# A change to a kernel

A Trainium2 kernel in raw Bass. Each change is traced through the code before it is run; then its result is given, and at the end why.

## The inputs

From the reference program:

~~~python
D_MODEL = 1024
BATCH = 1
SEQ = 512
DEPTH = 2
DEC_BATCH = 8
DEC_SEQ = 4
PAST_LEN = 2048
PAGE_SIZE = 128
N_MIXERS = 2
N_LRU_LAYERS = (DEPTH + 1) // 2
N_SWA_LAYERS = DEPTH // 2
D_RNN = D_MODEL
LRU_BLOCKS = 8
LRU_BLOCK = D_RNN // LRU_BLOCKS
CONV_W = 4
LRU_C = 8.0
N_HEADS = 16
HEAD_DIM = 64
N_KV_HEADS = 2
GROUP = N_HEADS // N_KV_HEADS
WINDOW = 128
BLK = WINDOW
QKV_DIM = (N_HEADS + 2 * N_KV_HEADS) * HEAD_DIM
D_FF = 4 * D_MODEL
ALPHA = (2.0 * DEPTH) ** 0.25
BETA = (8.0 * DEPTH) ** -0.25
LN_EPS = 1e-5
kernel_name = 'hybrid_rglru_swa_sink_decoder_step'
~~~

The reference program's inputs, by name, type and shape:

~~~text
x_prompt: float32 [1, 512, 1024]
x_sample: float32 [8, 4, 1024]
state_lru_h: float32 [1, 8, 1024]
state_lru_conv: float32 [1, 8, 3, 1024]
cache_swa_k: float32 [1, 8, 128, 2, 64]
cache_swa_v: float32 [1, 8, 128, 2, 64]
lru_w_x: float32 [1, 1024, 1024]
lru_b_x: float32 [1, 1024]
lru_w_y: float32 [1, 1024, 1024]
lru_b_y: float32 [1, 1024]
lru_conv_w: float32 [1, 4, 1024]
lru_conv_b: float32 [1, 1024]
lru_w_ga: float32 [1, 8, 128, 128]
lru_b_ga: float32 [1, 8, 128]
lru_w_gi: float32 [1, 8, 128, 128]
lru_b_gi: float32 [1, 8, 128]
lru_lam: float32 [1, 1024]
lru_w_out: float32 [1, 1024, 1024]
lru_b_out: float32 [1, 1024]
swa_w_qkv: float32 [1, 1024, 1280]
swa_b_qkv: float32 [1, 1280]
swa_sinks: float32 [1, 16]
swa_w_o: float32 [1, 1024, 1024]
swa_b_o: float32 [1, 1024]
mlp_w_up: float32 [2, 1024, 4096]
mlp_w_down: float32 [2, 4096, 1024]
ln1_g: float32 [2, 1024]
ln1_b: float32 [2, 1024]
ln2_g: float32 [2, 1024]
ln2_b: float32 [2, 1024]
~~~

## The kernel

This version passes the check below. Parts that the changes do not touch are left out, as marked.

~~~python
import numpy as np
import concourse.bass as bass
from concourse import mybir
from contextlib import ExitStack
F32 = mybir.dt.float32
F32R = mybir.dt.float32r
ALU = mybir.AluOpType
ACT = mybir.ActivationFunctionType
AX = mybir.AxisListType
D = 1024
SEQ, DEC_B, DEC_T = 512, 8, 4
NS = DEC_B * DEC_T
TOK = SEQ + NS
KT = D // 128
# ... lines 15 to 23 left out
HALF = [(0, 256), (256, TOK - 256)]
HW = TOK - 256
# ... lines 26 to 36 left out
def tile_pos(L, h, m):
    return 16 * L + 8 * h + m
TILES = (0, 1, 2, 4, 5, 6, 3, 7, 8, 12, 9, 16, 13, 10, 14, 11, 15)
DEC = TILES.index(16)
# ... lines 41 to 45 left out
BANKS = 8
def build(nc, xp_t, xs_t, vec, w_y, w_x, w_ga, w_gi, w_out, w_qkv, w_o, w_up, w_down,
          ck_t, cache_k, cache_v, y_t, small, k_p, v_p, k_s, v_s):
    ctx = ExitStack()
    with ctx:
        top = [nc.sbuf_base]
        def place(name, shape, dt, at=None):
            size = int(np.prod(shape[1:])) * 4
            if at is None:
                at = (top[0] + 31) // 32 * 32
                top[0] = at + size
            t = nc.alloc_sbuf_tensor_at(name, shape, dt, offset=at)
            t_at[name] = at
            return t
        t_at = {}
# ... lines 61 to 74 left out
        ones = place("ones", [128, 128], F32)
# ... lines 76 to 82 left out
        th_g = place("th_g", [128, 2, HW], F32)
        decay = place("decay", [128, 2, HW], F32)
        u = place("u", [128, 2, 3 + 256], F32)
        us = place("us", [128, 2, DEC_B, 3 + DEC_T], F32)
# ... lines 87 to 92 stand in the diff
        msq = place("msq", [128, HW], F32, t_at["decay"])
        relu = place("relu", [128, 2, HW], F32, t_at["xc_even"])
        h_sq = place("h_sq", [128, 2, HW], F32, t_at["th_g"])
# ... lines 96 to 98 left out
        h22 = place("h22", [128, 2, HW], F32, t_at["decay"])
# ... lines 100 to 132 left out
        bank = ctx.enter_context(nc.psum_tensor("bank", [128, BANKS, 512], F32))
        def sem(name):
            return ctx.enter_context(nc.semaphore(name))
        s_vec = sem("vec_loaded")
        s_xa = [sem(f"x_half_a_loaded_{k}") for k in range(4)]
        s_xb = sem("x_half_b_loaded")
        s_arrived = [sem(f"slab_arrived_{i}") for i in range(STAGES)]
        s_whi, s_wlo = sem("slab_hi_done"), sem("slab_lo_done")
        s_unit = sem("unit_done")
        s_evA, s_evV = sem("read_by_scalar"), sem("read_by_vector")
        s_xhi, s_xlo, s_res0 = sem("x_hi_done"), sem("x_lo_done"), sem("residual_ready")
        s_const = sem("constants_ready")
        s_sp, s_spe = sem("softplus_in"), sem("softplus_exp")
        s_dv = sem("derived_ready")
        s_halo, s_conv = sem("halo_ready"), sem("conv_done")
        s_xchi, s_xclo = sem("xc_hi_done"), sem("xc_lo_done")
        s_root, s_gated = sem("root_ready"), sem("gated_ready")
        s_scan, s_p = sem("scan_done"), sem("product_ready")
# ... lines 151 to 156 stand in the diff
        s_hhi, s_hsq, s_hlo = sem("hidden_hi"), sem("hidden_sq"), sem("hidden_lo")
        s_tsum = sem("weight_sum_ready")
        s_ssum = sem("token_sum_ready")
        s_scaled = sem("residual_scaled")
        s_shi, s_slo = sem("token_sum_hi_done"), sem("token_sum_lo_done")
        s_cache = sem("cache_loaded")
        s_tok = sem("token_major_transposed")
        s_tokc = sem("token_major_copied")
        s_sc, s_sm, s_max = sem("scores_done"), sem("scores_masked"), sem("max_ready")
        s_exp, s_den, s_nrm = sem("exp_done"), sem("denominators_ready"), sem("probs_normed")
        s_pt, s_pt_read = sem("probs_transposed"), sem("probs_t_copied")
        s_pv, s_ohi, s_olo = sem("values_done"), sem("mixed_hi"), sem("mixed_lo")
        s_rows, s_rowsc = sem("decode_rows_done"), sem("decode_rows_copied")
        s_fin, s_finsq, s_finvar = sem("final_sums_done"), sem("final_mean_squared"), sem("final_variance_ready")
        s_finstd, s_diag, s_finroot = sem("final_deviation_ready"), sem("diagonal_ready"), sem("final_root_spread")
        s_yfin = sem("y_out_vector")
        s_out, s_kept, s_kv_kept = sem("trunk_written"), sem("states_written"), sem("new_keys_values_written")
        s_seqA, s_seqV, s_seqP = sem("scalar_order"), sem("vector_order"), sem("pool_order")
        block = ctx.enter_context(nc.Block())
        def psum(l, c, p, t):
            n = chunk_unit(l, c, {P1: 6, P6: 6, P7: 6, P4: 6, P5: 4, P3: 4, P2: 2}[p])
            return bank[:, (n + t) % BANKS, :]
# ... lines 179 to 182 left out
        mark = {}
        special = {}
        def plan(name, who, banks=()):
            mark[name] = len(reader)
# ... lines 187 to 189 left out
        def bank_of(n):
            return special[n] if n in special else n % BANKS
# ... lines 192 to 201 left out
        def plan_tiles(name, L, banks=()):
            plan((name, L, 0), "V" * 8, banks)
            plan((name, L, 1, 0), "V" * ahead(L))
            plan(("ln", L, 0), "AV")
            plan((name, L, 1, 1), "V" * (8 - ahead(L)))
        def plan_mlp(l):
            plan(("ln", 2 * l, 1), "AV")
# ... lines 209 to 211 left out
            plan(("ln", 2 * l + 1, 0), "AV")
            plan(("last_rest", l), "A" * 3 + "V" * 8)
        def chunk_unit(l, c, at):
            if c == 0:
                return mark[("first", l)] + at
            if c < CHUNKS - 1:
                return mark[("loop", l)] + 32 * (c - 1) + at
            return mark[("last", l)] + at if at < 13 else mark[("last_rest", l)] + at - 13
# ... lines 220 to 228 left out
        def unit_of(name, L, h, m):
            if name == "down":
                return down_unit(L // 2, CHUNKS - 1, h, m)
            if h == 0:
                return mark[(name, L, 0)] + m
            return mark[(name, L, 1, 0)] + m if m < ahead(L) else mark[(name, L, 1, 1)] + m - ahead(L)
        plan_tiles("o", 0)
        plan_mlp(0)
        plan(("ln", 1, 1), "AV")
        plan(("qkv", 0, 0), "AAAA")
        plan(("qkv", 1, 0), "AAAA")
        ab = [(mark[("qkv", 0, 0)] + k) % BANKS for k in range(BANKS)]
# ... lines 241 to 245 left out
        plan(("qkv", 2, 1), "AA", FILL[0:2])
        def qkv_unit(g, h, t):
            return mark[("qkv", 1, 1, 2)] + t - 2 if (g, h) == (1, 1) and t >= 2 else mark[("qkv", g, h)] + t
# ... lines 249 to 254 stand in the diff
        uv = [w_up[l].rearrange("(k p) c -> p k c", p=128) for l in range(2)]
        dwv = [w_down[l].rearrange("(k p) c -> p k c", p=128) for l in range(2)]
        def quad(view, g, j):
# ... lines 258 to 284 left out
        def plan_mlp_jobs(l):
# ... lines 286 to 289 left out
            for c in range(1, CHUNKS - 1):
                ring[0] = w0 + 8 * c
                b = [arrive() for _ in range(4)]
                d = [arrive() for _ in range(4)]
# ... lines 294 to 324 left out
        for p in range(4):
            frees(("pair", p), mark[("y", 2 * p + 1)] + 2)
# ... lines 327 to 365 left out
        def _(sp):
# ... lines 367 to 372 left out
            def load(j, src):
                if emptied[j] is not None:
                    sp.wait_ge(s_wlo, emptied[j] + 1)
# ... lines 376 to 382 left out
            def load_down(l, c, i=0):
                for k, emptier in enumerate((T2, T3, T4, B22)):
                    sp.wait_ge(s_wlo, i * SPLITS + (split_no(l, c, emptier) + 1))
# ... lines 386 to 389 left out
            def load_blocks(l, c, i=0, freed=None):
                for b in range(4):
                    sp.wait_ge(s_wlo, i * SPLITS + freed[b])
# ... lines 393 to 423 left out
            for p in range(4):
# ... lines 425 to 432 left out
                sp.wait_ge(s_wlo, emptied[j] + 1)
# ... lines 434 to 478 left out
        def _(act):
# ... lines 480 to 485 left out
            def split(js):
                for j in js:
                    hi, _, raw = split_targets(j)
                    kind, w = jobs[j]
                    act.wait_ge(s_arrived[where[j][0]], where[j][1])
                    if kind == "w" and w >= SLOTS:
                        act.wait_ge(s_unit, free_at[w - SLOTS])
                    if kind == "g" and j >= 14:
                        act.wait_ge(s_unit, mark[("gate", 2 * ((j - 4) // 5) - 3)] + 4)
                    A(hi, raw, ACT.Copy).then_inc(s_whi, 1)
            def split_in(l, c, k, freed, i=0):
                j = split_no(l, c, k)
                hi, _, raw = split_targets(j)
                if k in SUMS:
                    act.wait_ge(s_tsum, i * 4 + (4 * ((CHUNKS - 2) * l + c - 1) + SUMS.index(k) + 1))
                else:
                    act.wait_ge(s_arrived[where[j][0]], i * 32 + where[j][1])
                act.wait_ge(s_unit, i * 32 + freed)
                A(hi, raw, ACT.Copy).then_inc(s_whi, 1)
            def unit(n):
                act.wait_ge(s_unit, n + 1)
# ... lines 507 to 550 left out
            def chain_root(s, last):
                _, n = HALF[s % 2]
                act.wait_ge(s_seqA, last)
                A(th_r[:, :, :n], th_r[:, :, :n], ACT.Sqrt).then_inc(s_root, 1)
            def chain_hi(s):
                p, (c0, n) = s // 2, HALF[s % 2]
                act.wait_ge(s_p, s + 1)
                A(m_hi[:, 2 * p:2 * p + 2, c0:c0 + n], z[:, s % 2, :, :n], ACT.Copy).then_inc(s_phi, 1)
# ... lines 559 to 566 left out
            def gelu(s, t):
                p, (_, n) = s // 2, HALF[s % 2]
                A(z[:, s % 2, t, :n], unit(mark[("y", s)] + t)[:, :n], ACT.Gelu_apprx_tanh,
                  bias=V("b_y", 2 * p + t)).then_inc(s_evA, 1)
            def gelu_in(t):
                A(z[:, 1, t, :], unit(mark[("y", 7)] + t)[:, :HW], ACT.Identity, bias=V("b_y", 6 + t))\
                    .then_inc(s_evA, 1)
            for s in range(8):
                h, (_, n) = s % 2, HALF[s % 2]
# ... lines 576 to 602 left out
                if s >= 1:
                    act.wait_ge(s_unit, mark[("gate", s - 1)] + 4)
                A(xc_hi[:, :, :n], xc[s % 2][:, :, :n], ACT.Copy).then_inc(s_xchi, 1)
# ... lines 606 to 621 left out
            def square(L, h, m):
                c0, n = HALF[h]
                pos = tile_pos(L, h, m)
                act.wait_ge(s_evV, read_by(unit_of("down" if L % 2 else "o", L, h, m) + 1, "V"))
                if pos >= 2:
                    act.wait_ge(s_s2, pos - 1)
# ... lines 628 to 631 left out
            act.wait_ge(s_evA, read_by(mark[("y", 7)] + 2, "A"))
# ... lines 633 to 636 left out
            def norm_stats(L, h):
                _, n = HALF[h]
                m0 = mark[("ln", L, h)]
                idx = 2 * L + h
                if idx:
                    act.wait_ge(s_xhat, 4 * idx)
# ... lines 643 to 648 stand in the diff
                for k in range(KT):
                    act.wait_ge(s_xhat, 4 * idx + k // 2 + 1)
                    g, b = V("ln_g", L * KT + k), V("ln_b", L * KT + k)
# ... lines 652 to 659 left out
            def tiles(L, early, late):
# ... lines 661 to 664 left out
                for m in range(4 if L == 0 else KT, KT):
                    split(early[m:m + 1])
# ... lines 667 to 676 left out
            def up(l, q, c=0, i=0):
# ... lines 678 to 680 left out
                act.wait_ge(s_unit, i * 24 + (n0 + 1))
                act.wait_ge(s_hsq, i * 8 + (t0 + 1))
                A(relu[:, q % 2, :n], bank[:, n0 % BANKS, :n], ACT.Relu).then_inc(s_evA, 1)
                act.wait_ge(s_evA, i * 8 + read_by(n0 + 1, "A"))
                A(m_hi[:, q % 4, c0:c0 + n], relu[:, q % 2, :n], ACT.Square).then_inc(s_hhi, 1)
            def token_sum(l, n, hi, raw):
                act.wait_ge(s_ssum, 4 * l + n)
                A(hi, raw, ACT.Copy).then_inc(s_shi, 1)
            def keep(l, c, i, p, t, dst):
                n0 = chunk_unit(l, c, p + t)
                act.wait_ge(s_unit, i * 32 + (n0 + 1))
                A(dst, psum(l, c, p, t)[:, 0:dst.shape[1]], ACT.Copy).then_inc(s_evA, 1)
            def hidden(l, c, i, n, t, h, ready):
                c0, w = HALF[h]
                act.wait_ge(*ready)
                A(m_hi[:, t:t + 2, c0:c0 + w], (h11, h12, h21, h22)[n][:, :, 0:w], ACT.Copy).then_inc(s_hhi, 2)
            def chunk(l, c, i=0):
# ... lines 698 to 723 left out
                act.wait_ge(s_unit, i * 32 + product_done(l, c, P4))
                b0 = chunk_unit(l, c, 6) % BANKS
# ... lines 726 to 733 left out
            def scale_residual(l, h):
                c0, n = HALF[h]
                if h == 0:
                    act.wait_ge(s_ylo, 8 * 4 * l + 8)
                else:
                    act.wait_ge(s_ssum, 4 * l + 3)
                for t in range(4):
                    a = acc[:, 2 * t:2 * t + 2, c0:c0 + n]
                    A(a, a, ACT.Copy, scale=ALPHA).then_inc(s_scaled, 1)
            def mlp(l):
# ... lines 744 to 770 left out
                split(range(j7, j7 + 4))
                for q in range(4):
                    for k in ((0, 1), (2,), (3,), ())[q]:
                        split([j7 + 4 + k])
# ... lines 775 to 780 stand in the diff
                up(l, 6, CHUNKS - 1)
                gj = job_at[("qkv", 0)][0]
                def beside(t):
                    if t == 1:
# ... lines 785 to 797 left out
            def qkv(g, h, ts=range(4)):
                c0, n = HALF[h]
                for t in ts:
# ... lines 801 to 805 left out
                    else:
                        bq = dv[:, 4, i - 2:i - 1]
                        if h == 1:
                            ordered(A(q_s[:, :, i - 2, :], src[:, 256:n].rearrange("p (b t) -> p b t", t=DEC_T),
                                      ACT.Identity, bias=bq, scale=HD ** -0.5))
# ... lines 811 to 817 stand in the diff
            norm_apply(1, 1, lambda t: qkv(1, 0, [t]))
            def exponentials(o):
                w = step_width(TILES[o])
                act.wait_ge(s_max, o + 1)
# ... lines 822 to 825 left out
            def take_transposes(o):
# ... lines 827 to 829 left out
                ins = A(probs_t[:, o % 2, 0, :], bank[:, TRANS[0], :], ACT.Copy)
                if step_width(TILES[o]) > WIN:
                    ordered(ins)
                    rows = NS if TILES[o] == 16 else 128
                    ins = A(probs_t[0:rows, o % 2, 1, :], bank[0:rows, TRANS[1], :], ACT.Copy)
                ins.then_inc(s_pt_read, 1)
            def take_mixed(o):
                act.wait_ge(s_pv, o + 1)
                dst, src = mixed(o, x_hi)
                A(dst, src, ACT.Copy).then_inc(s_ohi, 1)
# ... lines 840 to 854 left out
            A(v_tok[:, :, :], bank[:, FILL[0], :].rearrange("p (n d) -> p n d", n=NB), ACT.Copy).then_inc(s_tokc, 1)
            act.wait_ge(s_tok, 2)
            A(k_tok[:, :], bank[:, FILL[1], 0:128], ACT.Copy).then_inc(s_tokc, 1)
            A(kv_new[:, :, :], bank[0:NS, FILL[1], 128:384].rearrange("p (n d) -> p n d", n=2), ACT.Copy)\
# ... lines 859 to 862 left out
            for o in range(2, 17):
# ... lines 864 to 872 left out
                if o == DEC:
                    act.wait_ge(s_rows, 1)
                    A(rows16[:, :, :, :], bank[:, PV[o % 2], 0:256].rearrange("p (v b d) -> p v b d", v=2, b=2),
                      ACT.Copy).then_inc(s_rowsc, 1)
# ... lines 877 to 891 left out
        def _(dve):
# ... lines 893 to 898 left out
            def split(js):
                for j in js:
                    hi, lo, raw = split_targets(j)
                    dve.wait_ge(s_whi, j + 1)
                    vt.tensor_tensor(lo, raw, hi.bitcast(F32), ALU.subtract).then_inc(s_wlo, 1)
            def split_in(l, c, k, i=0):
# ... lines 905 to 907 left out
                vt.tensor_tensor(lo, raw, hi.bitcast(F32), ALU.subtract).then_inc(s_wlo, 1)
            def weight_sum(l, c, k, i=0):
# ... lines 910 to 917 left out
                if k != T1:
                    dve.wait_ge(s_tsum, i * 4 + (n + SUMS.index(k)))
                if k == T1 and c > 1:
                    dve.wait_ge(s_wlo, i * SPLITS + (split_no(l, c - 1, T1) + 1))
                if k in (T2, T4):
                    dve.wait_ge(s_wlo, i * SPLITS + (split_no(l, c, B11 if k == T2 else B21) + 1))
                vt.tensor_tensor(dst, a, b, ALU.subtract).then_inc(s_tsum, 1)
            def halves(k):
                return x_hi[:, k:k + 4, 0:256].bitcast(F32), x_lo[:, k:k + 4, 0:256].bitcast(F32)
            def token_sums_12(l):
# ... lines 928 to 934 left out
                vt.tensor_tensor(raw_b[:, :, 0:256], raw_b[:, :, 0:256], lo, ALU.subtract).then_inc(s_ssum, 1)
            def token_sum_3(l, part):
                hi, lo = halves(0)
                if part == 0:
# ... lines 939 to 941 left out
                    vt.tensor_tensor(raw_a[:, :, 0:256], acc[:, 0:4, 256:512], hi, ALU.subtract).then_inc(s_seqV, 1)
                else:
                    dve.wait_ge(s_seqV, seq[0])
                    vt.tensor_tensor(raw_a[:, :, 0:256], raw_a[:, :, 0:256], lo, ALU.subtract).then_inc(s_ssum, 1)
# ... lines 946 to 950 left out
            def token_lo(l, n, lo, hi, raw):
                dve.wait_ge(s_shi, 4 * l + n)
                vt.tensor_tensor(lo, raw, hi.bitcast(F32), ALU.subtract).then_inc(s_slo, 1)
            def unit(n):
                dve.wait_ge(s_unit, n + 1)
                return bank[:, bank_of(n), :]
            def x_split(h, ks=range(4)):
                c0, n = HALF[h]
                for k in ks:
                    dve.wait_ge(s_xhi, 4 * h + k + 1)
                    vt.tensor_tensor(x_lo[:, 2 * k:2 * k + 2, c0:c0 + n], acc[:, 2 * k:2 * k + 2, c0:c0 + n],
                                     x_hi[:, 2 * k:2 * k + 2, c0:c0 + n].bitcast(F32), ALU.subtract).then_inc(s_xlo, 1)
            vt.memset(ones[:, :], 1.0 / D).then_inc(s_const, 1)
# ... lines 964 to 1009 left out
            def gated(s):
                _, n = HALF[s % 2]
                dve.wait_ge(s_evA, read_by(mark[("gate", s)] + 4, "A"))
                vt.scalar_tensor_tensor(th_g[:, :, :n], th_g[:, :, :n], 1.0, xc[s % 2][:, :, :n], ALU.add, ALU.mult)\
                    .then_inc(s_gated, 1)
            def recur(s):
# ... lines 1016 to 1044 left out
                if s < 7:
                    dve.wait_ge(s_evA, read_by(mark[("y", s)] + 2, "A"))
# ... lines 1047 to 1049 left out
            def conv_lo(s):
                n = HALF[s % 2][1]
                dve.wait_ge(s_xchi, s + 1)
                if s:
                    dve.wait_ge(s_unit, mark[("gate", s - 1)] + 4)
                vt.tensor_tensor(xc_lo[:, :, :n], xc[s % 2][:, :, :n], xc_hi[:, :, :n].bitcast(F32), ALU.subtract)\
                    .then_inc(s_xclo, 1)
            def product_lo(s):
                p, (c0, n) = s // 2, HALF[s % 2]
                dve.wait_ge(s_phi, s + 1)
                vt.tensor_tensor(m_lo[:, 2 * p:2 * p + 2, c0:c0 + n], z[:, s % 2, :, :n],
                                 m_hi[:, 2 * p:2 * p + 2, c0:c0 + n].bitcast(F32), ALU.subtract).then_inc(s_plo, 1)
# ... lines 1062 to 1065 left out
            for s in range(8):
# ... lines 1067 to 1073 left out
                dve.wait_ge(s_evA, read_by(mark[("x", s)] + 2, "A"))
# ... lines 1075 to 1126 left out
            def tile_done(L, h, m, src, n_read):
# ... lines 1128 to 1132 left out
                pos = tile_pos(L, h, m)
# ... lines 1134 to 1136 left out
                if pos:
                    dve.wait_ge(s_s1, pos)
                s1 = sums[h][0]
                if m == 0:
                    vt.tensor_copy(s1[:, :n], acc[:, m, c0:c0 + n]).then_inc(s_s1, 1)
                else:
                    vt.tensor_tensor(s1[:, :n], acc[:, m, c0:c0 + n], s1[:, :n], ALU.add).then_inc(s_s1, 1)
            def norm_stats(L, h):
                _, n = HALF[h]
                m0 = mark[("ln", L, h)]
                idx = 2 * L + h
                dve.wait_ge(s_evA, read_by(m0 + 1, "A"))
                ordered(vt.tensor_tensor(msq[:, :n], mean[:, :n], mean[:, :n], ALU.mult))
# ... lines 1150 to 1155 stand in the diff
                idx = 2 * L + h
                def pair(a, t):
                    return a[:, 2 * t:2 * t + 2, c0:c0 + n]
                def wide(a):
                    return a[:, 0:n].rearrange("p (o n) -> p o n", o=1).broadcast_to([128, 2, n])
                def low(t):
# ... lines 1162 to 1164 left out
                    vt.tensor_tensor(pair(x_lo, t), pair(acc, t), pair(x_hi, t).bitcast(F32), ALU.subtract)\
                        .then_inc(s_ylo, 2)
                for t in range(4):
                    seq[0] += 1
                    vt.tensor_tensor(pair(acc, t), pair(acc, t), wide(mean), ALU.subtract).then_inc(s_seqV, 1)
# ... lines 1170 to 1182 left out
            def tiles(name, L, early, late):
# ... lines 1184 to 1187 left out
                for m in range(4 if L == 0 else KT, KT):
                    add_tile(name, L, 0, m)
                    if m % 2:
                        split(early[m // 2:m // 2 + 1])
# ... lines 1192 to 1198 left out
            def up(l, q, c=0, i=0):
# ... lines 1200 to 1208 left out
                vt.tensor_tensor(m_lo[:, q % 4, c0:c0 + n], h_sq[:, q % 2, :n],
                                 m_hi[:, q % 4, c0:c0 + n].bitcast(F32), ALU.subtract).then_inc(s_hlo, 1)
            def accumulate(l, c, h, m, i=0):
# ... lines 1212 to 1214 left out
                dve.wait_ge(s_unit, i * 32 + (n0 + 1))
# ... lines 1216 to 1218 left out
                vt.tensor_tensor(a, bank[:, n0 % BANKS, :n], a, ALU.add).then_inc(s_evV, 1)
            def accumulate_pair(l, h, m):
                c0, n = HALF[h]
                n0 = down_unit(l, 0, h, m)
                b0 = n0 % BANKS
                a = acc[:, m:m + 2, c0:c0 + n]
                dve.wait_ge(s_unit, n0 + 2)
                dve.wait_ge(s_scaled, 8 * l + 4 * h + m // 2 + 1)
                vt.tensor_tensor(a, bank[:, b0:b0 + 2, :n], a, ALU.add).then_inc(s_evV, 2)
            def combine(l, c, i, at, p, kept, kept_at):
                n0 = chunk_unit(l, c, at)
                dve.wait_ge(s_unit, i * 32 + (n0 + 1))
# ... lines 1231 to 1239 left out
            def hidden_lo(l, c, i, n, t, h):
                c0, w = HALF[h]
                dve.wait_ge(s_hhi, i * 8 + ((CHUNKS * l + c) * 8 + 2 * n + 2))
                vt.tensor_tensor(m_lo[:, t:t + 2, c0:c0 + w], (h11, h12, h21, h22)[n][:, :, 0:w],
                                 m_hi[:, t:t + 2, c0:c0 + w].bitcast(F32), ALU.subtract).then_inc(s_hlo, 2)
# ... lines 1245 to 1295 left out
            def mlp(l):
# ... lines 1297 to 1307 left out
                def sums(t):
                    if t < 3:
                        accumulate_pair(l, 0, 2 * t + 2)
                norm_apply(2 * l, 1, sums, first_sums,
# ... lines 1312 to 1347 left out
                    accumulate(l, CHUNKS - 2, 1, m)
                for q in range(4):
                    for k in ((0, 1), (2,), (3,), ())[q]:
                        split([j7 + 4 + k])
# ... lines 1352 to 1357 stand in the diff
                def ups(t):
                    if t == 0:
                        up(l, 6, CHUNKS - 1)
                def tail(t):
# ... lines 1362 to 1366 left out
                        add_tile("down", L, 1, 2 * t - 2)
                        add_tile("down", L, 1, 2 * t - 1)
                norm_apply(L, 0, tail, ups,
# ... lines 1370 to 1375 stand in the diff
            split([o1])
            dve.wait_ge(s_res0, 2 * KT)
            add_tile("o", 0, 0, 0)
# ... lines 1379 to 1381 left out
            add_tile("o", 0, 0, 3)
            gated(7)
            recur(7)
# ... lines 1385 to 1390 stand in the diff
            def mask_max(o):
                T = TILES[o]
                w = step_width(T)
# ... lines 1394 to 1422 left out
            def mixed_lo(o):
                dve.wait_ge(s_ohi, o + 1)
                dst, src = mixed(o, x_lo)
                hi, _ = mixed(o, x_hi)
                vt.tensor_tensor(dst, src, hi.bitcast(F32), ALU.subtract).then_inc(s_olo, 1)
# ... lines 1428 to 1448 left out
            dve.wait_ge(s_wlo, job_at[("o", 1, 0)][0] + 8)
# ... lines 1450 to 1455 left out
            def centre(t):
                dve.wait_ge(s_sqt, tile_pos(3, 1, 2 * t + 1) + 1)
                seq[0] += 1
                vt.tensor_tensor(columns(t), columns(t), spread(mean_bank), ALU.subtract).then_inc(s_seqV, 1)
# ... lines 1460 to 1485 left out
        def _(pool):
# ... lines 1487 to 1496 left out
            def low_product(s):
                p, (c0, n) = s // 2, HALF[s % 2]
                pool.wait_ge(s_phi, s + 1)
                pt.tensor_tensor(m_lo[:, 2 * p:2 * p + 2, c0:c0 + n], z[:, s % 2, :, :n],
                                 m_hi[:, 2 * p:2 * p + 2, c0:c0 + n].bitcast(F32), ALU.subtract).then_inc(s_plo, 1)
# ... lines 1502 to 1506 left out
            def add_square(L, h, m):
                _, n = HALF[h]
# ... lines 1509 to 1512 left out
                if pos:
                    pool.wait_ge(s_s2, pos)
                if m == 0:
                    pt.tensor_copy(s2[:, :n], squares[:, pos % 2, :n]).then_inc(s_s2, 1)
                else:
                    pt.tensor_tensor(s2[:, :n], squares[:, pos % 2, :n], s2[:, :n], ALU.add).then_inc(s_s2, 1)
            def residual(L, h):
                c0, n = HALF[h]
                idx = 2 * L + h
                for k in range(KT):
                    a = acc[:, k, c0:c0 + n]
                    if L == 1:
                        pool.wait_ge(s_ylo, 8 * 3 + (k + 1 if h else 2))
# ... lines 1526 to 1553 left out
            pool.wait_ge(s_unit, down_unit(0, CHUNKS - 2, 0, 7) + 1)
# ... lines 1555 to 1566 left out
            def slab_lo(j):
                hi, lo, raw = split_targets(j)
                pool.wait_ge(s_whi, j + 1)
                pool.wait_ge(s_wlo, j)
                pt.tensor_tensor(lo, raw, hi.bitcast(F32), ALU.subtract).then_inc(s_wlo, 1)
# ... lines 1572 to 1589 left out
        def _(pe):
            mm = nc.tensor.matmul
            def free_bank(n):
                if n >= BANKS:
                    prev = used_before(n)
                    who = reader[prev]
                    pe.wait_ge(s_evA if who == "A" else s_evV, read_by(prev + 1, who))
            def product(n, width, pieces, gate={}):
                out = bank[:, bank_of(n), :width]
                last = len(pieces) - 1
                for k, (wh, wl, xh, xl) in enumerate(pieces):
                    if k in gate:
                        pe.wait_ge(*gate[k])
                    mm(out, wh, xh, start=(k == 0), stop=False)
                    mm(out, wh, xl, start=False, stop=False)
                    ins = mm(out, wl, xh, start=False, stop=(k == last))
                ins.then_inc(s_unit, 1)
# ... lines 1607 to 1612 left out
            def pair_unit(n, w0, t, h):
                free_bank(n)
# ... lines 1615 to 1620 left out
            def gates(s):
                p, h = s // 2, s % 2
                n = HALF[h][1]
                pe.wait_ge(s_wlo, job_at[("gates", p)][0] + 1)
                pe.wait_ge(s_xclo, s + 1)
                for t in range(2):
                    for g in range(2):
                        n0 = mark[("gate", s)] + 2 * t + g
                        free_bank(n0)
                        off = 256 * t + 128 * g
                        product(n0, n, [(gate_hi[:, p % 2, off:off + 128], gate_lo[:, p % 2, off:off + 128],
                                         xc_hi[:, t, :n], xc_lo[:, t, :n])])
# ... lines 1633 to 1638 stand in the diff
                pe.wait_ge(s_s2, tile_pos(L, h, 7) + 1)
                free_bank(n0 + 1)
                mm(bank[:, (n0 + 1) % BANKS, :n], ones[:, :], sums[h][1][:, :n], start=True, stop=True)\
                    .then_inc(s_unit, 1)
            def group_by_k(ns, h, pieces_of, ready, middle=None):
                width = HALF[h][1]
                for n in ns:
                    free_bank(n)
                for k in range(KT):
                    for on in ready(k):
                        pe.wait_ge(*on)
                    for t, n in enumerate(ns):
                        wh, wl, xh, xl = pieces_of(t)[k]
                        out = bank[:, n % BANKS, :width]
                        mm(out, wh, xh, start=(k == 0), stop=False)
                        mm(out, wh, xl, start=False, stop=False)
                        ins = mm(out, wl, xh, start=False, stop=(k == KT - 1))
                        if k == KT - 1:
                            ins.then_inc(s_unit, 1)
                    if k == 2 and middle:
                        middle()
            def group_by_half(n0, h, pieces_of, ready, middle=None, early=3):
                width = HALF[h][1]
                for t in range(4):
                    free_bank(n0 + t)
                def step(t, k):
                    wh, wl, xh, xl = pieces_of(t)[k]
                    out = bank[:, bank_of(n0 + t), :width]
                    mm(out, wh, xh, start=(k == 0), stop=False)
                    mm(out, wh, xl, start=False, stop=False)
                    ins = mm(out, wl, xh, start=False, stop=(k == KT - 1))
                    if k == KT - 1:
                        ins.then_inc(s_unit, 1)
                for k in range(4):
# ... lines 1673 to 1676 left out
                    if middle and k == early:
                        middle()
                for t in range(4):
                    for k in range(4, KT):
                        if t == 0:
# ... lines 1682 to 1687 stand in the diff
            for s in range(8):
                p, h = s // 2, s % 2
                j, w0 = job_at[("pair", p)]
                if s == 0:
# ... lines 1692 to 1694 left out
                    group_by_k(range(2), 0, pieces0,
                               lambda k: ((s_xlo, k // 2 + 1), (s_wlo, k // 4 + 1)))
                else:
                    if s == 1:
                        pe.wait_ge(s_xlo, 8)
                    pe.wait_ge(s_wlo, j + 2)
                    for t in range(2):
                        pair_unit(mark[("x", s)] + t, w0, t, h)
                if s:
                    gates(s - 1)
                pe.wait_ge(s_wlo, j + 4)
                for t in range(2):
                    pair_unit(mark[("y", s)] + t, w0 + 2, t, h)
            def one_step(n0, t, k, h, pieces_of):
                wh, wl, xh, xl = pieces_of(t)[k]
                out = bank[:, (n0 + t) % BANKS, :HALF[h][1]]
                mm(out, wh, xh, start=(k == 0), stop=False)
                mm(out, wh, xl, start=False, stop=False)
                ins = mm(out, wl, xh, start=False, stop=(k == KT - 1))
                if k == KT - 1:
                    ins.then_inc(s_unit, 1)
            def two_tiles(n0, pieces_of):
                for t in range(2):
                    free_bank(n0 + t)
# ... lines 1719 to 1724 left out
            def first_tiles(n0, j, pieces_of):
                def step(t, k):
                    one_step(n0, t, k, 0, pieces_of)
                for pair in ((0, 1), (2, 3)):
                    for t in pair:
                        free_bank(n0 + t)
                    for k in range(KT - 2):
                        pe.wait_ge(s_wlo, j + 1 + k // 2)
# ... lines 1733 to 1736 left out
                pe.wait_ge(s_wlo, j + 4)
# ... lines 1738 to 1741 left out
            def late_tile(m):
                j, w0 = job_at[("o", 1, m // 4)]
                n0 = unit_of("o", 2, 0, m)
                pe.wait_ge(s_wlo, j + 4)
                pe.wait_ge(s_olo, 8)
                free_bank(n0)
                product(n0, HALF[0][1], quad_pieces(w0, m % 4, 0))
            def project(l):
                L = 2 * l
                src = (m_hi, m_lo) if l == 0 else (x_hi, x_lo)
                for h in range(l, 2):
                    for m in range(KT):
                        j, w0 = job_at[("o", l, m // 4)]
                        if l == 0 and h == 0:
# ... lines 1756 to 1758 left out
                            if m == 4:
                                group_by_half(n0, 0, lambda t: quad_pieces(w0, t, 0, *src),
                                              lambda k: ((s_wlo, j + 1 + k // 2),))
# ... lines 1762 to 1776 left out
            def down(l, c, h, w0, i=0):
# ... lines 1778 to 1781 left out
                for k in range(4):
                    pe.wait_ge(s_hlo, i * 8 + (t0 + k + 1))
                    if h == 0 and 0 < c < CHUNKS - 1:
                        pe.wait_ge(s_wlo, i * SPLITS + (split_no(l, c, DOWN[k]) + 1))
                    elif h == 0:
                        pe.wait_ge(s_wlo, slabs_of(l, c) + 5 + k)
                    for m in range(4):
# ... lines 1789 to 1793 left out
                        if k == 3:
                            ins.then_inc(s_unit, 1)
# ... lines 1796 to 1798 left out
            def up(l, c, h, w0, ts=range(4)):
                if h == 0:
                    pe.wait_ge(s_wlo, slabs_of(l, c) + 4)
# ... lines 1802 to 1805 left out
            def winograd(l, c, p, t, w0, i, k_w, width, xs, fresh, free):
# ... lines 1807 to 1816 left out
                ins.then_inc(s_unit, 3 if (p, t) == (P4, 1) else 1)
            def chunk_up(l, c, w0, i=0):
# ... lines 1819 to 1829 left out
                def weights(k_w):
                    pe.wait_ge(s_wlo, i * SPLITS + (split_no(l, c, k_w) + 1))
# ... lines 1832 to 1897 left out
            def scores(o):
# ... lines 1899 to 1904 left out
                if T < 16:
# ... lines 1906 to 1908 left out
                    for v in range(2):
                        for e in range(2):
                            ins = mm(bank[:, b0 + v, 256 * e:256 * e + w],
                                     q_tile(2 * (T % 4) + e)[HD * v:HD * v + HD, WIN * n:WIN * n + WIN],
                                     k_t[HD * v:HD * v + HD, lo:lo + w], start=True, stop=True)
                else:
                    pe.wait_ge(s_cache, 32)
                    for v in range(2):
                        for bq in range(2):
                            for j in range(4):
# ... lines 1919 to 1921 left out
                                mm(out[:, 0:WIN], qs, kc_t[HD * v:HD * v + HD, b, :], start=True, stop=True)
                                ins = mm(out[:, WIN:WIN + NS], qs, k_t[HD * v:HD * v + HD, SEQ:TOK],
# ... lines 1924 to 1936 left out
            def values(o):
# ... lines 1938 to 1945 left out
                for v in range(2):
# ... lines 1947 to 1949 left out
                    for kb, blk in enumerate(blocks):
                        ins = mm(out, v_tok[:, blk, HD * v:HD * v + HD],
# ... lines 1952 to 1954 left out
            def decode_rows():
# ... lines 1956 to 1958 left out
                for v in range(2):
                    for bq in range(2):
                        at = 256 * v + 128 * bq
                        out = bank[:, PV[o % 2], 64 * (2 * v + bq):64 * (2 * v + bq) + HD]
                        mm(out, probs_t[0:NS, o % 2, 1, at:at + 128], kv_new[:, 1, HD * v:HD * v + HD],
                           start=True, stop=False)
                        for j in range(4):
                            ins = mm(out[32 * j:32 * j + 32, :], probs_t[:, o % 2, 0, at + 32 * j:at + 32 * j + 32],
                                     vc[:, 4 * bq + j, HD * v:HD * v + HD], start=False, stop=True)
                ins.then_inc(s_rows, 1)
            def decode_columns():
                pe.wait_ge(s_rowsc, 1)
                for v in range(2):
                    for bq in range(2):
                        ins = mm(bank[HD * v:HD * v + HD, PV[DEC % 2], 128 * bq:128 * bq + 128],
                                 rows16[:, v, bq, :], ident, start=True, stop=True)
# ... lines 1975 to 1984 stand in the diff
                if g == 2:
                    pe.wait_ge(s_wlo, j + 2)
                    pair_unit(n0, w0, t, h)
                    return
# ... lines 1989 to 1995 stand in the diff
            qkv(1, 1, 0)
            scores(2)
            qkv(1, 1, 1)
# ... lines 1999 to 2033 left out
            mean_of, squares_of = sums[1]
            pe.wait_ge(s_s1, tile_pos(3, 1, 6) + 1)
            mm(bank[:, mean_bank, 0:HW], ones[:, :], mean_of[:, :], start=True, stop=False)
            pe.wait_ge(s_evV, read_by(unit_of("down", 3, 1, 7) + 1, "V"))
            mm(bank[:, mean_bank, 0:HW], ones[:, :], acc[:, KT - 1, 256:TOK], start=False, stop=True).then_inc(s_fin, 1)
            for b in range(3):
                out = bank[0:96, column_bank, b:b + 1]
                mm(out, mean_of[:, 96 * b:96 * b + 96], ones[:, 0:1], start=True, stop=False)
                ins = mm(out, acc[:, KT - 1, 256 + 96 * b:352 + 96 * b], ones[:, 0:1], start=False, stop=True)
            ins.then_inc(s_fin, 1)
            last = tile_pos(3, 1, 7)
            pe.wait_ge(s_s2, last)
            pe.wait_ge(s_sqt, last + 1)
            for b in range(3):
                out = bank[0:96, square_bank, b:b + 1]
                mm(out, squares_of[:, 96 * b:96 * b + 96], ones[:, 0:1], start=True, stop=False)
                ins = mm(out, sqt[:, last % 2, 96 * b:96 * b + 96], ones[:, 0:1], start=False, stop=True)
            ins.then_inc(s_fin, 1)
            pe.wait_ge(s_diag, 1)
            for b in range(3):
                ins = mm(bank[:, root_bank, 96 * b:96 * b + 96], ones[0:96, :], diag[:, b, :], start=True, stop=True)
# ... lines 2055 to 2125 left out
~~~

## The check

Each version is built for the chip and then run in the instruction-level simulator with its race detector on. The run must end, and the outputs must be finite and agree with the reference within bounds. A version can fail by a data race, a semaphore race, a deadlock, NaN or inf, wrong values, a read of memory that it has not written, or a refusal by the build. The simulator fills memory that was never written with NaN and refuses most reads of bytes that still belong to an earlier tile.

## Change 1, to the kernel above

~~~diff
--- before.py
+++ after.py
@@ -87,6 +87,9 @@
         sums = [[place("sum_a", [128, HW], F32, t_at["z"]), place("sumsq_a", [128, HW], F32, t_at["z"] + 4 * HW)],
                 [place("sum_b", [128, HW], F32), place("sumsq_b", [128, HW], F32)]]
         sqt = place("sqt", [128, 2, HW], F32, t_at["sq"])
+        red_lo = place("red_lo", [128, 2, HW], F32R)
+        red_hi = place("red_hi", [128, 2, HW], F32R, t_at["u"])
+        ones_r = place("ones_r", [128, 128], F32R, t_at["u"] + 8 * HW)
         xc = [xc_at, place("xc_odd", [128, 2, HW], F32, t_at["sum_b"])]
         mean = place("mean", [128, HW], F32, t_at["th_r"])
         rstd = place("rstd", [128, HW], F32, t_at["th_r"] + 4 * HW)
@@ -151,6 +154,7 @@
         s_phi, s_plo = sem("product_hi_done"), sem("product_lo_done")
         s_gelu = sem("last_gelu_done")
         s_sqt, s_s1, s_s2 = sem("square_ready"), sem("sum_added"), sem("square_added")
+        s_redhi, s_redlo, s_ones = sem("sum_hi_done"), sem("sum_lo_done"), sem("ones_rounded")
         s_var, s_std = sem("variance_ready"), sem("deviation_ready")
         s_xhat, s_y, s_ylo, s_res = sem("normed"), sem("y_ready"), sem("y_lo_done"), sem("residual_done")
         s_yout = [sem("y_out_even"), sem("y_out_odd")]
@@ -249,6 +253,9 @@
         plan_tiles("o", 2, [FILL[m % 2] for m in range(KT)])
         plan_mlp(1)
         mean_bank, column_bank, square_bank, root_bank = (bank_of(unit_of("down", 3, 1, m)) for m in range(4))
+        SPLIT_SUMS = ((1, 0), (1, 1), (3, 0))
+        def sum_no(L, h, part):
+            return 2 * SPLIT_SUMS.index((L, h)) + part
         def read_by(n, who):
             return sum(1 for r in reader[:n] if r == who)
         yv, xv, ov, qv, pv = (w.rearrange("(k p) c -> p k c", p=128) for w in (w_y, w_x, w_out, w_qkv, w_o))
@@ -643,6 +650,14 @@
                 A(mean[:, :n], unit(m0)[:, :n], ACT.Copy).then_inc(s_evA, 1)
                 act.wait_ge(s_var, idx + 1)
                 A(rstd[:, :n], msq[:, :n], ACT.Sqrt).then_inc(s_std, 1)
+            def sum_hi(L, h, part):
+                _, n = HALF[h]
+                no = sum_no(L, h, part)
+                act.wait_ge((s_s1, s_s2)[part], tile_pos(L, h, 7) + 1)
+                if no >= 2:
+                    act.wait_ge(s_unit, mark[("ln", *SPLIT_SUMS[no // 2 - 1])] + part + 1)
+                    act.wait_ge(s_redlo, no - 1)
+                A(red_hi[:, part, :n], sums[h][part][:, :n], ACT.Copy).then_inc(s_redhi, 1)
             def norm_apply(L, h, beside=lambda t: None):
                 c0, n = HALF[h]
                 idx = 2 * L + h
@@ -775,6 +790,8 @@
                     up(l, q, CHUNKS - 1)
                 for m in range(KT):
                     square(L, 0, m)
+                sum_hi(L, 0, 0)
+                sum_hi(L, 0, 1)
                 up(l, 4, CHUNKS - 1)
                 norm_stats(L, 0)
                 up(l, 5, CHUNKS - 1)
@@ -811,7 +828,9 @@
                         A(q_tile(i - 2)[:, c0:c0 + 256], src[:, 0:256], ACT.Identity, bias=bq, scale=HD ** -0.5)\
                             .then_inc(s_evA, 1)
             qj = [job_at[("qkv", g)][0] for g in range(3)]
+            sum_hi(1, 1, 0)
             split([qj[1]])
+            sum_hi(1, 1, 1)
             norm_stats(1, 1)
             split(range(qj[1] + 1, qj[1] + 4))
             qkv(0, 0)
@@ -1150,6 +1169,14 @@
                 vt.tensor_tensor(msq[:, :n], unit(m0 + 1)[:, :n], msq[:, :n], ALU.subtract).then_inc(s_evV, 1)
                 dve.wait_ge(s_evV, read_by(m0 + 2, "V"))
                 vt.tensor_scalar(msq[:, :n], msq[:, :n], 0.0, EPS, ALU.max, ALU.add).then_inc(s_var, 1)
+            def sum_lo(L, h, part):
+                _, n = HALF[h]
+                no = sum_no(L, h, part)
+                dve.wait_ge(s_redhi, no + 1)
+                if no >= 2:
+                    dve.wait_ge(s_unit, mark[("ln", *SPLIT_SUMS[no // 2 - 1])] + part + 1)
+                vt.tensor_tensor(red_lo[:, part, :n], sums[h][part][:, :n], red_hi[:, part, :n].bitcast(F32),
+                                 ALU.subtract).then_inc(s_redlo, 1)
             def norm_apply(L, h, after_low=lambda t: None, after_mult=lambda t: None, after_centre=lambda: None,
                            after_root=lambda: None):
                 c0, n = HALF[h]
@@ -1352,6 +1379,9 @@
                     up(l, q, CHUNKS - 1)
                 for m in range(KT):
                     add_tile("down", L, 0, m)
+                vt.tensor_copy(ones_r[:, :], ones[:, :]).then_inc(s_ones, 1)
+                sum_lo(L, 0, 0)
+                sum_lo(L, 0, 1)
                 up(l, 4, CHUNKS - 1)
                 norm_stats(L, 0)
                 gj = job_at[("qkv", 0)][0]
@@ -1370,6 +1400,8 @@
                            after_centre=lambda: up(l, 5, CHUNKS - 1))
                 for m in range(4, KT):
                     add_tile("down", L, 1, m)
+                    if l == 0 and m == KT - 1:
+                        sum_lo(L, 1, 0)
                     if l == 0 and m > 4:
                         split([gj + m - 4])
             o1 = job_at[("o", 0, 1)][0]
@@ -1385,6 +1417,7 @@
             tiles("o", 0, (), next_slabs(("mlp", 0)))
             mlp(0)
             qj = job_at[("qkv", 1)][0]
+            sum_lo(1, 1, 1)
             split([qj])
             norm_stats(1, 1)
             norm_apply(1, 1, after_centre=lambda: split([qj + 1, qj + 2]), after_root=lambda: split([qj + 3]))
@@ -1633,6 +1666,15 @@
             def norm_sums(L, h):
                 _, n = HALF[h]
                 n0 = mark[("ln", L, h)]
+                if (L, h) in SPLIT_SUMS:
+                    pe.wait_ge(s_ones, 1 + L // 2)
+                    for part in range(2):
+                        pe.wait_ge(s_redlo, sum_no(L, h, part) + 1)
+                        free_bank(n0 + part)
+                        out = bank[:, (n0 + part) % BANKS, :n]
+                        mm(out, ones_r[:, :], red_hi[:, part, :n], start=True, stop=False)
+                        mm(out, ones_r[:, :], red_lo[:, part, :n], start=False, stop=True).then_inc(s_unit, 1)
+                    return
                 pe.wait_ge(s_s1, tile_pos(L, h, 7) + 1)
                 free_bank(n0)
                 mm(bank[:, n0 % BANKS, :n], ones[:, :], sums[h][0][:, :n], start=True, stop=True).then_inc(s_unit, 1)
@@ -1682,6 +1724,8 @@
                             for on in ready(k):
                                 pe.wait_ge(*on)
                         step(t, k)
+                    if middle and early == KT + t:
+                        middle()
             pe.wait_ge(s_const, 1)
             for _ in range(WARM):
                 mm(bank[:, BANKS - 1, 0:128], ones[:, :], ones[:, :], start=True, stop=True)
@@ -1975,10 +2019,10 @@
                 ins.then_inc(s_pv, 1)
             project(0)
             mlp(0)
-            def qkv_group(g, h, middle=None):
+            def qkv_group(g, h, middle=None, early=3):
                 j, w0 = job_at[("qkv", g)]
                 group_by_half(qkv_unit(g, h, 0), h, lambda t: quad_pieces(w0, t, h),
-                              lambda k: ((s_wlo, j + k // 2 + 1), (s_ylo, 8 * (2 + h) + k + 1)), middle)
+                              lambda k: ((s_wlo, j + k // 2 + 1), (s_ylo, 8 * (2 + h) + k + 1)), middle, early)
             def qkv(g, h, t):
                 j, w0 = job_at[("qkv", g)]
                 n0 = qkv_unit(g, h, t)
@@ -1989,7 +2033,7 @@
                 free_bank(n0)
                 product(n0, HALF[h][1], quad_pieces(w0, t, h))
             ident = V("ident", 0, 128)
-            qkv_group(0, 0, lambda: norm_sums(1, 1))
+            qkv_group(0, 0, lambda: norm_sums(1, 1), KT)
             qkv_group(1, 0)
             qkv_group(0, 1, lambda: scores(0))
             scores(1)
~~~

### Trace

1. The hunks in order.
 - Placement: `red_lo` is new space of 2·288·4 = 2304 bytes; `red_hi` sits at the address of `u`; `ones_r` sits at `u` + 8·288 = `u` + 2304.
 - Semaphores: `s_redhi`, `s_redlo`, `s_ones`.
 - Plan: `SPLIT_SUMS` and `sum_no` are added; no `plan(...)` call moves.
 - Scalar: `sum_hi` is defined, called twice in `mlp(l)` for (L,0), and called around `split([qj[1]])` for (1,1).
 - Vector: `sum_lo` is defined; `ones_r` is copied in `mlp(l)`; `sum_lo(L,0,·)`, `sum_lo(1,1,0)` and `sum_lo(1,1,1)` are called.
 - Tensor: `norm_sums` gets a split branch using `ones_r`, `red_hi` and `red_lo`.
 - `group_by_half` gets a second place for `middle`, and `qkv_group` passes `early`; `qkv_group(0, 0, ...)` passes `KT`.

2. `sum_no` values: (1,0) gives 0 and 1, (1,1) gives 2 and 3, (3,0) gives 4 and 5. `s_redhi` and `s_redlo` rise by one each in that order on both engines. Scalar runs (1,0,0), (1,0,1), (1,1,0), (1,1,1), (3,0,0), (3,0,1). Vector runs the same sequence: `sum_lo(L, 1, 0)` comes in `mlp(0)` after tile 7 and `sum_lo(1, 1, 1)` after `mlp(0)`. Waits `no + 1` therefore match.

3. Do the buffers get reused too early? For no = 2, Scalar waits `s_unit` at `mark[("ln",1,0)] + 1` and `s_redlo` at 1. For no = 3 it waits +2 and 2. For no = 4 the index `no // 2 - 1` is 1, which names (1,1), with `s_redlo` at 3. The first two pairs cover the matmul that read `red_hi` and the subtract that read it. The third depends on the count for (1,1) meaning what it says; step 7 tests that.

4. Operand legality: `red_hi`, `red_lo` and `ones_r` are F32R in SBUF, written by Scalar, Vector and Vector. The matmul output is at most 288 fp32 columns, inside one bank of 512. Every column read, `:n`, was written for that n. The space total cannot be formed from the printed lines.

5. What lies under `ones_r`? `u` is 2·259·4 = 2072 bytes from a multiple of 32. `us` then starts at `u` + 2080 and takes 2·8·7·4 = 448 bytes, ending at `u` + 2528. The next line places `sum_a` and `sumsq_a` at fixed addresses, then `place("sum_b", [128, HW], F32)` from the top: 2528 = 79·32, so `sum_b` starts at `u` + 2528. `ones_r` covers 2304 to 2816. The last 288 bytes, columns 56 to 127, are `sum_b` columns 0 to 71.

6. Is `ones_r` intact when read? For (1,0) it is: `vt.tensor_copy(ones_r[:, :], ones[:, :])` comes after the layer-0 use of `sum_b`. Then `norm_apply(L, 0, tail, ...)` runs `add_tile("down", L, 1, 2 * t - 2)`, and for m = 0 the sum is `vt.tensor_copy(s1[:, :n], acc[...])` with `s1 = sums[1][0]`, that is `sum_b`. This overwrites columns 56 to 127 of `ones_r`. For the copy, `norm_sums(1, 1)` waits only `s_ones` at `1 + L // 2` = 1, which that earlier copy already gave. The next copy comes in `mlp(1)`. So the (1,1) means and squares on partitions 56 to 127 are weighted by residual sums instead of 1/1024. Tensor reads after `s_redlo` reaches 3, and the `sum_b` writes precede that on Vector, so these accesses are ordered. The result would be finite, since `msq` is clamped by `ALU.max` with 0.0 before the root, but wrong.

7. Now the moved `middle`. In `qkv_group(0, 0, lambda: norm_sums(1, 1), KT)`, `early` is 8. The first loop has k = 0 to 3, so `k == early` never holds. In the second loop, after t = 0 has run k = 4 to 7, `early == KT + t` holds at 8 = 8 + 0. By then `step(0, 7)` has executed `if k == KT - 1: ins.then_inc(s_unit, 1)`. Is that the increment the plan expects?

8. The plan reads `plan(("ln", 1, 1), "AV")` and then `plan(("qkv", 0, 0), "AAAA")`, with `mark[name] = len(reader)`. Call the first mark N. The ln units are N and N + 1, and the qkv units are N + 2 to N + 5. Before the change, `middle` ran at k = 3, when no tile had finished, so the increments came as ln, ln, then qkv. After it, they come as:
 - `s_unit` = N + 1: qkv tile 0 finished.
 - N + 2: ln part 0 finished.
 - N + 3: ln part 1 finished.
 - N + 4 to N + 6: qkv tiles 1 to 3.

9. Who reads by those counts? Scalar `norm_stats(1, 1)` does `A(mean[:, :n], unit(m0)[:, :n], ACT.Copy)`, where `unit` waits `s_unit` at N + 1. That is met by qkv tile 0. The ln part 0 matmul into bank N % 8 is issued after it, behind `s_redlo` at 3 and `free_bank`. Vector reads `unit(m0 + 1)` after N + 2, which is met by ln part 0, while part 1 is still being written.

10. Does another wait order the Scalar read after the matmul? Scalar's preceding `sum_hi(1, 1, 1)` waits `s_s2`, the (1,0) units and `s_redlo` at 2, all of which come before the (1,1) reduction. Vector's `sum_lo(1,1,·)` feeds Tensor, not the reverse. So Scalar may read the bank before or while Tensor writes it. The Trainium skill's PSUM page says a TensorE write and a ScalarE read on the same bank and quadrant are not arbitrated by the hardware and raise a collision. Vector's read has the same shape.

11. Could a hang come first? Vector stops in `sum_lo(1, 1, 0)` for `s_redhi` at 3, before `split([gj + 3])`. Scalar's `sum_hi(1, 1, 0)` needs `s_s1` at 32, which `add_tile` for m = 7 gives just before, and `s_redlo` at 1. Neither needs the later split. The high split of `gj + 3` sits in left-out Scalar lines; nothing printed closes a cycle.

12. The DMA that keeps the convolution states may read `u` or `us`; its lines are left out, so no finding rests on it.

13. Weighing: two faults stand. The unit counts of (1,1) are shifted by one, leaving the mean and square banks read with nothing ordering them after the writes. That absence of order holds on every schedule and is met at the reduction itself. The clobbered `ones_r` would show only as wrong output values at the end. The race detector should stop on the bank read first, so a data race is the forecast, with wrong values second.

Verdict before the run: it fails with a data race (chance of passing: 3 in 100).

### Result

The version read memory that it had not written, or went out of bounds.

~~~text
RuntimeError: Attempt to read data for sbuf tensor ones_r_81 (id: 38) accessed memory that's potentially conflicting with
  - sum_b_76 (line 57, 
~~~

## Trying a fix

Step 6 found it: the message, cut after "line 57,", names `ones_r_81` (id: 38) and `sum_b_76`, the overlapping pair. `ones_r` needs bytes of its own until the (3, 0) sums. Steps 7 to 10 name a second fault: `middle` must precede `step(0, 7)`.

~~~diff
--- before.py
+++ after.py
@@ -90,5 +90,5 @@
         red_lo = place("red_lo", [128, 2, HW], F32R)
         red_hi = place("red_hi", [128, 2, HW], F32R, t_at["u"])
-        ones_r = place("ones_r", [128, 128], F32R, t_at["u"] + 8 * HW)
+        ones_r = place("ones_r", [128, 128], F32R)
         xc = [xc_at, place("xc_odd", [128, 2, HW], F32, t_at["sum_b"])]
         mean = place("mean", [128, HW], F32, t_at["th_r"])
@@ -1724,7 +1724,7 @@
                             for on in ready(k):
                                 pe.wait_ge(*on)
+                        if middle and t == 0 and k == early:
+                            middle()
                         step(t, k)
-                    if middle and early == KT + t:
-                        middle()
             pe.wait_ge(s_const, 1)
             for _ in range(WARM):
@@ -2034,5 +2034,5 @@
                 product(n0, HALF[h][1], quad_pieces(w0, t, h))
             ident = V("ident", 0, 128)
-            qkv_group(0, 0, lambda: norm_sums(1, 1), KT)
+            qkv_group(0, 0, lambda: norm_sums(1, 1), KT - 1)
             qkv_group(1, 0)
             qkv_group(0, 1, lambda: scores(0))
~~~

With 512 bytes of its own, `ones_r` shares nothing with `sum_b`. At `early` = 7 the two ln increments again precede that of qkv tile 0, so the counts for (1, 1) match the plan, and the reduction still comes late. The waits before it are unchanged, so no cycle is added. The main risks are the space total, which the printed lines do not give, and `red_hi` over `u`, which left-out reads may still use. Chance of passing: 68 in 100.

The patched version was refused by the build.

~~~text
AssertionError: SBUF tensor ones_r_81 at offset=228960 size=512 overflows SBUF (229472 > 229376)
  line 2159, in kernel: build(nc, *args)
  line 92, in build: ones_r = place("ones_r", [128, 128], F32R)
  line 57, in place: t = nc.alloc_sbuf_tensor_at(name, shape, dt, offset=at)
~~~

### A second try, on top of the first

The first cause is not refuted: the build stopped in placement, so nothing ran. The patch fell short on space. `ones_r_81` at 228960 with 512 bytes ends at 229472, and the limit is 229376: 96 bytes too many, 416 free at that line. Only its last 288 bytes lack room at the old address: `u` to the end of `us` is 2528 bytes, and `red_hi` plus `ones_r` take 2304 + 512 = 2816. A repair has to supply 288 bytes between `us` and `sum_b`. A spacer of 72 columns of 4 bytes does: `sum_b` then starts at `u` + 2816, a multiple of 32, where `ones_r` ends. Up to `red_lo` the top is then 229248. The order of `middle` stays as patched.

~~~diff
--- before.py
+++ after.py
@@ -85,4 +85,5 @@
         u = place("u", [128, 2, 3 + 256], F32)
         us = place("us", [128, 2, DEC_B, 3 + DEC_T], F32)
+        place("us_tail", [128, 72], F32)
         sums = [[place("sum_a", [128, HW], F32, t_at["z"]), place("sumsq_a", [128, HW], F32, t_at["z"] + 4 * HW)],
                 [place("sum_b", [128, HW], F32), place("sumsq_b", [128, HW], F32)]]
@@ -90,5 +91,5 @@
         red_lo = place("red_lo", [128, 2, HW], F32R)
         red_hi = place("red_hi", [128, 2, HW], F32R, t_at["u"])
-        ones_r = place("ones_r", [128, 128], F32R)
+        ones_r = place("ones_r", [128, 128], F32R, t_at["u"] + 8 * HW)
         xc = [xc_at, place("xc_odd", [128, 2, HW], F32, t_at["sum_b"])]
         mean = place("mean", [128, HW], F32, t_at["th_r"])
~~~

`ones_r` now covers `u` + 2304 to `u` + 2816, so the running sums in `sum_b` no longer reach it, and 128 bytes remain free after `red_lo`. A left-out placement from the top that needs more than these would be refused again. The count order of (1, 1) has not yet been run, and left-out reads of `u` or `us` stay a smaller risk. Chance of passing: 70 in 100.

The patched version passed the check.

The run confirms the space total, and that no left-out placement needs more than the 128 free bytes. The spacer cures the overlap, for 288 bytes; the `middle` hunks, which put the reduction one step earlier, are for the second fault. No run tested the `middle` hunks alone, and the patched version was not run on a chip. Try 1's "until the (3, 0) sums" is too long: `mlp(1)` copies `ones_r` again. Try 2's "has to supply" is too strong: it takes the old address and the single copy before the (1, 1) sums as given.

## Why change 1 failed

The deciding rule is in the check's text: most reads of bytes that still belong to another tile are refused. Before the change, `norm_sums` read `ones`, a tile with its own place, so no write to `sum_b` could reach the weights. That the (1, 1) matmul is the refused read is likely, because the (1, 0) read precedes the writes to `sum_b`.

A chip would be harmed: by the addresses in the code, 72 columns of weights become sums, so the means on partitions 56 to 127 are wrong (not run).

The trace in hindsight. Step 5 found the overlap, with correct bytes, and step 6 the overwrite, but step 6 closed with "The result would be finite" and "but wrong", and step 13 repeated that it "would show only as wrong output values". The check's text says that most such reads are refused, and this one was, which made the clobber an error at the read itself.

Step 13 then ranked "the bank read first". The printed order speaks against this: `step(0, 7)` gives the increment that releases Scalar, and Tensor's next matmuls are the ones that read `ones_r`. So the refused read likely comes before the Scalar read of the bank can be judged.

The count shift of steps 7 to 10 stands in the code, but no run shows it. The patched version does not have it: `if middle and t == 0 and k == early` runs the sums before `step(0, 7)` increments.

Step 3 left its third wait to step 7; steps 7 and 8 found the count shifted, but no step returned to the wait. The wait itself is harmless: `sum_hi(3, 0)` needs `s_s1` from `mlp(1)`, long after those units.

To carry over. When a new tile is placed at a fixed address over older ones, add up its end in bytes and list every later write to each tile beneath it up to the last read. Under this check, an overlap written between copy and read is for most reads a refused read, not merely wrong values.
